# A change to a kernel

A Trainium2 kernel in Tile for eight cores. Each change is traced through the code before it is run; then its result is given, and at the end why.

## The inputs

From the reference program:

~~~python
D_MODEL = 1024
BATCH = 1
SEQ = 512
DEPTH = 1
CHUNK = 64
RMS_EPS = 1e-6
SSD_HEADS = 16
SSD_HEAD_DIM = 64
SSD_INNER = SSD_HEADS * SSD_HEAD_DIM
SSD_GROUPS = 2
SSD_STATE = 128
CONV_K = 4
CONV_DIM = SSD_INNER + 2 * SSD_GROUPS * SSD_STATE
ATTN_HEADS = 16
ATTN_KV_HEADS = 4
ATTN_HEAD_DIM = 64
ATTN_WIDTH = ATTN_HEADS * ATTN_HEAD_DIM
KV_WIDTH = ATTN_KV_HEADS * ATTN_HEAD_DIM
WINDOW = 128
WINDOW_CHUNKS = WINDOW // CHUNK
BAND = WINDOW_CHUNKS * CHUNK
N_BRANCH = 2
IN_SPLITS = (SSD_INNER, CONV_DIM, SSD_HEADS, ATTN_WIDTH, KV_WIDTH, KV_WIDTH, N_BRANCH * D_MODEL)
IN_WIDTH = SSD_INNER + CONV_DIM + SSD_HEADS + ATTN_WIDTH + 2 * KV_WIDTH + N_BRANCH * D_MODEL
N_EXPERTS = 64
TOP_K = 6
N_ROUTE_GROUPS = 8
TOPK_GROUPS = 4
EXPERT_FF = 256
SHARED_FF = 256
ROUTE_SCALE = 2.5
kernel_name = "hybrid_ssd_swa_moe_adaln_block"
~~~

The reference program's inputs, by name, type and shape, before any split over the cores:

~~~text
x: bfloat16 [1, 512, 1024]
c: bfloat16 [1, 1024]
ada_w: bfloat16 [1, 1024, 6144]
ada_b: bfloat16 [1, 6144]
norm1_g: bfloat16 [1, 1024]
w_in: bfloat16 [1, 1024, 6160]
conv_w: bfloat16 [1, 4, 1536]
conv_b: bfloat16 [1, 1536]
dt_bias: bfloat16 [1, 16]
a_log: bfloat16 [1, 16]
d_skip: bfloat16 [1, 16]
ssd_norm_g: bfloat16 [1, 1024]
attn_sinks: bfloat16 [1, 16]
w_branch_ssd: bfloat16 [1, 1024, 1024]
w_branch_attn: bfloat16 [1, 1024, 1024]
w_out: bfloat16 [1, 1024, 1024]
norm2_g: bfloat16 [1, 1024]
router_w: bfloat16 [1, 1024, 64]
router_bias: bfloat16 [1, 64]
exp_w_gate: bfloat16 [1, 64, 1024, 256]
exp_w_up: bfloat16 [1, 64, 1024, 256]
exp_w_down: bfloat16 [1, 64, 256, 1024]
sh_w_gate: bfloat16 [1, 1024, 256]
sh_w_up: bfloat16 [1, 1024, 256]
sh_w_down: bfloat16 [1, 256, 1024]
final_g: bfloat16 [1024]
~~~

## The kernel

This version passes the check below. Parts that the changes do not touch are left out, as marked.

~~~python
import ml_dtypes
import numpy as np
import concourse.bass as bass
import concourse.tile as tile
from concourse import mybir
F32 = mybir.dt.float32
BF = mybir.dt.bfloat16
ACT = mybir.ActivationFunctionType
ALU = mybir.AluOpType
AX = mybir.AxisListType
ALL8 = ("core_a", "core_b", "hbm")
GROUPS = [list(range(8))]
def input_shard_spec():
    return {
        "dt_bias": (None, ALL8),
        "a_log": (None, ALL8),
        "d_skip": (None, ALL8),
        "attn_sinks": (None, ALL8),
        "ssd_norm_g": (None, ALL8),
        "exp_w_gate": (None, ALL8, None, None),
        "exp_w_up": (None, ALL8, None, None),
        "exp_w_down": (None, ALL8, None, None),
    }
def _consts():
    o = np.arange(128)[:, None]
    n = np.arange(128)[None, :]
# ... lines 27 to 35 left out
    return c.astype(ml_dtypes.bfloat16)
def _consts2():
    c = np.zeros((128, 704), np.float32)
    o = np.arange(128)
    c[:, 0:512] = np.arange(512)[None, :]
    for j in range(4):
        for e in range(8):
            b = 512 + (j * 8 + e) * 6
            c[:, b] = o
            c[:, b + 1] = 128 * j
            c[:, b + 2] = 8 * (o % 64)
            c[:, b + 3] = 2 * j + o // 64
    return c
def _slopes():
    s = (2.0 ** (-8.0 * np.arange(1, 17) / 16)).astype(np.float32).reshape(8, 1, 2)
    return np.ascontiguousarray(np.broadcast_to(s, (8, 128, 2)))
class Mem:
    LIMIT = 207 * 1024
    def __init__(self, pool):
        self.pool, self.live, self.peak = pool, {}, 0
    def alloc(self, shape, dt, name, top=False):
# ... lines 57 to 71 left out
        t = self.pool.tile(list(shape), dt, name=name, tag=name, offset=off)
        self.live[name] = (off, n)
        t_name[id(t)] = (t, name)
        return t
    def free(self, *tiles):
        for t in tiles:
            del self.live[t_name.pop(id(t))[1]]
t_name = {}
def kernel(tc, ins, outs):
    nc = tc.nc
    out = outs[0]
    V, S, G, T = nc.vector, nc.scalar, nc.gpsimd, nc.tensor
# ... lines 84 to 89 left out
    with tc.sbuf_pool(name="sb", bufs=1) as sb, tc.psum_pool(name="ps", bufs=7) as psp, tc.psum_pool(name="psb", bufs=1) as psb, \
            tc.tile_pool(name="dr", bufs=1, space=bass.MemoryType.DRAM) as drp:
        cnt = [0]
        mem = Mem(sb)
        def st(shape, dt=F32, name=None, pool=None, top=False):
            cnt[0] += 1
            return mem.alloc(shape, dt, name or f"t{cnt[0]}", top)
        fr = mem.free
        def ps(shape=(128, 512), dt=F32):
            cnt[0] += 1
            return psp.tile(list(shape), dt, tag="ps", name=f"p{cnt[0]}")
        with tc.manual_schedule(engines={mybir.EngineType.PE, mybir.EngineType.Pool}):
# ... lines 102 to 106 left out
            V.memset(prow[1][:], 0.0)
            def rows_in(i, src, n, w=128):
                r = row[i]
                nc.scalar.dma_start(prow[i][r:r + n, 0:w], src)
                row[i] += n
                return r
            def after(inst, dep):
                tc.add_manual_dep(inst.ins, dep.ins.name, mybir.DependencyInfo(mybir.DependencyClass.Sync, mybir.DependencyReason.DATA), reason="load order")
                return inst
# ... lines 116 to 162 left out
            II = IIt[:]
# ... lines 164 to 175 left out
            prm = st([128, 32], F32, "prm")
            def prm_in(i, dst):
                p = ps((128, 32), BF)
                T.transpose(p[:], prow[i][:], idb[0:32, 0:32])
                V.tensor_copy(dst[:], p[:])
# ... lines 181 to 189 left out
            modall = st([128, 8, 6], F32, "modall")
            def ada(i0, i1):
                n_ = i1 - i0
                mod = st([128, n_], F32)
# ... lines 194 to 227 left out
            tc.add_manual_dep(V.tensor_scalar(rt[:], ss[:], 1.0 / 1024, 1e-6, ALU.mult, ALU.add).ins, a1.ins.name,
# ... lines 229 to 251 left out
            pb = psb.tile([128, 512], F32, name="pb")
            bias_ = st([128, 8], F32, "biasc")
            bi_n = [0]
            def proj(w, m):
                p = ps()
                i = bi_n[0]
                bi_n[0] += 1
                for k in range(8):
                    T.matmul(p[0:m, :], lhsT=w[:, k, :], rhs=hi[:, k, :], start=(k == 0), stop=False)
                    T.matmul(p[0:m, :], lhsT=w[:, k, :], rhs=lo[:, k, :], start=False, stop=(k == 7))
                for k in range(8):
                    T.matmul(pb[0:m, 2 * i:2 * i + 2], lhsT=w[:, k, :], rhs=shl[:, k, :], start=(k == 0), stop=(k == 7))
                V.tensor_reduce(bias_[0:m, i:i + 1], pb[0:m, 2 * i:2 * i + 2], AX.X, ALU.add)
                return p, bias_[:, i:i + 1]
            def conv(p, b, m, rw_, rb_, nm, pool=False):
                w4 = prm[0:m, rw_:rw_ + 4]
                ws = st([m, 1], F32)
# ... lines 269 to 310 left out
            bcd = drp.tile([8, 64, 512], F32, name="bcd")
# ... lines 312 to 315 left out
            BT = st([128, 512], F32, "BT")
            CT = st([128, 512], F32, "CT")
# ... lines 318 to 336 left out
            chain = [ct_in, ct_in]
            def load(dst, src):
                d = after(nc.sync.dma_start(dst, src), chain[-2])
                chain.append(d)
# ... lines 341 to 352 left out
            wex = []
            def load_expert(e):
                wgu = st([128, 8, 512], BF, f"wgu{e}", top=True)
                load(wgu[:, :, 0:256], ins["exp_w_gate"][0, e, :, :].rearrange("(p k) f -> p k f", k=8))
                load(wgu[:, :, 256:512], ins["exp_w_up"][0, e, :, :].rearrange("(p k) f -> p k f", k=8))
                wd = st([128, 2, 1024], BF, f"wd{e}", top=True)
                load(wd[:], ins["exp_w_down"][0, e, :, :].rearrange("(k p) d -> p k d", p=128))
                wex.append((wgu, wd))
# ... lines 361 to 438 left out
            V.tensor_copy(rows[:, 3, :], mod25[:, :, 3])
            rhl = st([128, 4, 2, 8], BF, "rhl")
            V.tensor_copy(rhl[:, :, 0, :], rows[:])
            V.tensor_tensor(rhl[:, :, 1, :], rows[:], rhl[:, :, 0, :], ALU.subtract)
            rexps = []
            for r, nm in enumerate(("g1b", "sh2b", "A2b", "g2b")):
                rexp = st([128, 2, 4, 2, 2, 32], BF, "rexp" + nm)
                for i in range(2):
                    for P in range(2):
                        G.tensor_copy(rexp[:, i, :, P, :, :], rhl[:, r, i, :].rearrange("p (h k) -> p k h", h=2).unsqueeze(3).broadcast_to([128, 4, 2, 32]))
                rexps.append(rexp)
            cw = st([128, 4, 8, 6], BF, "cw")
            G.tensor_copy(cw[:], cs2[:, 512:704].rearrange("p (j e c) -> p j e c", j=4, e=8))
            offs = [0, 512, 896, 1152]
            M = [st([128, 1280], F32, f"M{h}") for h in range(2)]
            for h in range(2):
                pa = ps()
                T.matmul(pa[:], lhsT=hsel[:, h, :], rhs=acs[:], start=True, stop=True)
                for i in range(4):
                    n, o = 512 - 128 * i, offs[i]
                    V.tensor_scalar(M[h][:, o:o + 128], pa[:, 128 * i:128 * i + 128], adt[:, i, h:h + 1], 0.0, ALU.subtract, ALU.min)
                    S.activation(M[h][:, o:o + 128], M[h][:, o:o + 128], ACT.Exp)
                    if i < 3:
                        S.activation(M[h][:, o + 128:o + n], pa[:, 128 * i + 128:512], ACT.Exp, bias=nas[:, i, h:h + 1])
            gts = st([128, 4, 256], F32, "gts")
            gcs = []
            def gate(g, w):
                p, b = proj(w, 128)
                V.tensor_scalar(bh[:, 1 + g:2 + g], b, 0.5, None, ALU.mult)
                gc = st([128, 512], F32, f"gc{g}")
                V.tensor_tensor(gc[:], p[:], rb[:], ALU.mult)
                S.activation(gc[:], gc[:], ACT.Tanh, scale=0.5, bias=bh[:, 1 + g:2 + g])
                gcs.append(gc)
                fr(w)
# ... lines 473 to 529 left out
            CB = st([128, 1280], F32, "CB")
# ... lines 531 to 544 left out
            PT = st([128, 4, 2, 256], F32, "PT")
# ... lines 546 to 581 left out
            S.activation(sndu[:, :, 0, :], ysv, ACT.Copy, scale=sng)
            V.scalar_tensor_tensor(sndu[:, :, 1, :], ysv, sng, sndu[:, :, 0, :], ALU.mult, ALU.subtract)
            nu = cc.remote_dma_broadcast_einops(rcvu[:], sndu[:], remote_sem=cc.sems[2], rearrange="R p S h q -> S p R h q")
            bc = []
            for rexp, nm in zip(rexps, ("g1b", "sh2b", "A2b", "g2b")):
                t = st([128, 512], F32, nm)
                p = ps()
                for kk in range(4):
                    for i in range(2):
                        T.matmul(p[:, 128 * kk:128 * kk + 128], lhsT=rexp[:, i, kk].rearrange("p P h r -> p (P h r)"), rhs=idb, start=(i == 0), stop=(i == 1))
                S.activation(t[:], p[:], ACT.Copy)
                bc.append(t)
            fr(*rexps)
            g1b, sh2b, A2b, g2b = bc
            sq = st([128, 512], F32, "sq")
            S.activation(sq[:], ysb[:], ACT.Square)
            cc.wait_inc(cc.sems[0], ng, acquire=[gr[0:64]])
            cc.wait_inc(cc.sems[1], na, acquire=[rcva[:]])
# ... lines 600 to 604 left out
            t2 = st([128, 512], F32, "t2")
            def branch(rc, w, r0, r1):
                p = ps()
                for r in range(r0, r1):
                    for i in range(2):
                        for n in range(2):
                            T.matmul(p[64 * n:64 * n + 64, :], lhsT=rc[:, r, i, :], rhs=w[:, r, 512 * n:512 * n + 512],
                                     start=(r == r0 and i == 0), stop=(r == r1 - 1 and i == 1), tile_position=(0, 64 * n))
                return p
# ... lines 614 to 631 left out
        with tc.manual_schedule(engines={mybir.EngineType.PE, mybir.EngineType.Pool}):
# ... lines 633 to 641 left out
            for c in range(2):
# ... lines 643 to 648 left out
                pk = pm[c][:, 0:256].rearrange("p (k n q) -> p k n q", k=2, n=2)
                S.activation(mT[:, 2 * c:2 * c + 2, :, 0, :], pk, ACT.Copy)
                V.tensor_tensor(mT[:, 2 * c:2 * c + 2, :, 1, :], pk, mT[:, 2 * c:2 * c + 2, :, 0, :], ALU.subtract)
            fr(t2, gr2, rcva, rcvu, wbs, wba, mg)
            p = ps()
            for k in range(8):
                kk, n = k // 2, k % 2
                for i in range(2):
                    for P in range(2):
                        for hh in range(2):
                            o = 64 * P + 32 * hh
                            T.matmul(p[o:o + 32, :], lhsT=mT[:, kk, n, i, 32 * P:32 * P + 32], rhs=wo[:, 4 * n + kk, 512 * hh:512 * hh + 512],
                                     start=(k == 0 and i == 0), stop=(k == 7 and i == 1), tile_position=(0, o))
            h2 = st([128, 512], F32, "h2")
            V.tensor_tensor(h2[:], p[:], g1b[:], ALU.mult)
            V.tensor_tensor(h2[:], h2[:], x_own[:], ALU.add)
            fr(wo, mT)
            junk2 = st([128, 512], BF, "junk2")
            def rnorm(src, np_, out_r):
                s2 = st([np_, 1], F32)
                S.activation(junk2[0:np_, :], src, ACT.Square, accum_out=s2[:])
                p = ps()
                T.matmul(p[0:np_, 0:1], lhsT=blk[0:np_, 0:np_], rhs=s2[:], start=True, stop=True)
                V.tensor_scalar(out_r, p[0:np_, 0:1], 1.0 / 1024, 1e-6, ALU.mult, ALU.add)
                G.tensor_tensor(out_r, out_r, mhalf[0:np_, 0:1], ALU.pow)
            r2 = st([128, 1], F32, "r2")
            rnorm(h2[:], 128, r2[:])
            ov = st([128, 4, 1024], BF, "ov")
            G.memset(ov[:], 0.0)
            n2 = st([128, 512], F32, "n2")
            V.scalar_tensor_tensor(n2[:], h2[:], r2[:], A2b[:], ALU.mult, ALU.mult)
            V.tensor_tensor(n2[:], n2[:], sh2b[:], ALU.add)
            n2b = st([128, 512], BF, "n2b")
            S.activation(n2b[:], n2[:], ACT.Copy)
            n2d = drp.tile([512, 1024], BF, name="n2d")
            n2v = n2d[:].rearrange("(R P r) (h c) -> P R r h c", R=8, P=2, h=2)
            ca = st([64, 8, 8], F32, "ca")
            xch = tc.collective(replica_groups=GROUPS, shared_outs=[n2d[:], ca[:]], sems=2)
            cc = xch.__enter__()
            n = 0
            for P in range(2):
                n += cc.remote_dma_broadcast_einops(n2v[P], n2b[64 * P:64 * P + 64, :], remote_sem=cc.sems[0], repeat="R (h r) c -> S R r h c", sizes={"h": 2})
            n2rows = n2d[:]
            p = ps()
            for kk in range(4):
                T.transpose(p[:, 128 * kk:128 * kk + 128], n2[:, 128 * kk:128 * kk + 128], ident)
            n2hl = st([128, 2, 8, 64], BF, "n2hl")
            for hh in range(2):
                pv = p[:].rearrange("p (k P h r) -> p k P h r", k=4, P=2, h=2)[:, :, :, hh, :]
                hv = n2hl[:, 0, 4 * hh:4 * hh + 4, :].rearrange("p k (P r) -> p k P r", P=2)
                S.activation(hv, pv, ACT.Copy)
                V.tensor_tensor(n2hl[:, 1, 4 * hh:4 * hh + 4, :].rearrange("p k (P r) -> p k P r", P=2), pv, hv, ALU.subtract)
            fr(g1b, sh2b, A2b, x_own)
            lg = ps()
            for k in range(8):
                for i in range(2):
                    T.matmul(lg[0:64, 0:64], lhsT=n2hl[:, i, k, :], rhs=rw[:, k, :], start=(k == 0 and i == 0), stop=(k == 7 and i == 1))
            scr = st([64, 64], F32, "scr")
            V.tensor_scalar(scr[:], lg[0:64, 0:64], -1.0, 80.0, ALU.mult, ALU.min)
            S.activation(scr[:], scr[:], ACT.Exp)
            V.tensor_scalar(scr[:], scr[:], 1.0, None, ALU.add)
            V.reciprocal(scr[:], scr[:])
            bi = st([64, 64], F32, "bi")
            V.tensor_tensor(bi[:], scr[:], rbb[:], ALU.add)
            t8 = st([64, 8, 8], F32, "t8")
            for g in range(8):
                V.max(t8[:, g, :], bi[:, 8 * g:8 * g + 8])
            gs = st([64, 8], F32, "gs")
            V.tensor_tensor(gs[:], t8[:, :, 0], t8[:, :, 1], ALU.add)
            gm = st([64, 8], F32, "gm")
            V.max(gm[:], gs[:])
            pen = st([64, 8], F32, "pen")
            V.tensor_scalar(pen[:], gs[:], gm[:, 3:4], 1.0, ALU.is_ge, ALU.subtract)
            V.tensor_scalar(pen[:], pen[:], 1e30, None, ALU.mult)
            V.tensor_tensor(bi[:].rearrange("p (g e) -> p g e", e=8), bi[:].rearrange("p (g e) -> p g e", e=8),
                            pen[:].unsqueeze(2).broadcast_to([64, 8, 8]), ALU.add)
            V.max(gm[:], bi[:])
            cmb = st([64, 64], F32, "cmb")
            wsum = st([64, 1], F32, "wsum")
            V.scalar_tensor_tensor(cmb[:], bi[:], gm[:, 5:6], scr[:], ALU.is_ge, ALU.mult, accum_out=wsum[:])
            V.reciprocal(wsum[:], wsum[:])
            V.tensor_scalar(cmb[:], cmb[:], wsum[:], 2.5, ALU.mult, ALU.mult)
            nca = cc.remote_dma_broadcast_einops(ca[:], cmb[:], remote_sem=cc.sems[1], rearrange="R q (S e) -> S q R e")
            cc.wait_inc(cc.sems[0], n, acquire=[n2d[:]])
            cc.wait_inc(cc.sems[1], nca, acquire=[ca[:]])
            xch.__exit__(None, None, None)
            p = ps()
            for k in range(8):
                T.matmul(p[0:64, :], lhsT=n2hl[:, 0, k, :], rhs=shg[:, k, :], start=(k == 0), stop=(k == 7))
            sh = st([64, 256], F32, "sh")
            S.activation(sh[:], p[0:64, 0:256], ACT.Silu)
            V.tensor_tensor(sh[:], sh[:], p[0:64, 256:512], ALU.mult)
            p = ps()
            for f in range(2):
                T.transpose(p[:, 64 * f:64 * f + 64], sh[:, 128 * f:128 * f + 128], ident[0:64, 0:64])
            shT = st([128, 2, 64], BF, "shT")
            V.tensor_copy(shT[:], p[:, 0:128].rearrange("p (f q) -> p f q", f=2))
            base = st([128, 512], F32, "base")
            p = ps()
            for f in range(2):
                for P in range(2):
                    for hh in range(2):
                        o = 64 * P + 32 * hh
                        T.matmul(p[o:o + 32, :], lhsT=shT[:, f, 32 * P:32 * P + 32], rhs=shd[:, f, 512 * hh:512 * hh + 512], start=(f == 0), stop=(f == 1), tile_position=(0, o))
            V.tensor_tensor(base[:], p[:], g2b[:], ALU.mult)
            V.tensor_tensor(base[:], base[:], h2[:], ALU.add)
            fr(shg, shd, n2hl, n2)
            for e in range(len(wex), 8):
                load_expert(e)
            cm = st([128, 4, 8], F32, "cm")
            V.tensor_copy(cm[0:64], ca[:, 0::2, :])
            V.tensor_copy(cm[64:128], ca[:, 1::2, :])
            mk = st([128, 5, 8], BF, "mk")
            pre = st([128, 5, 8], BF, "pre")
            V.memset(pre[:, 0, :], 0.0)
            V.tensor_scalar(mk[:, 0:4], cm[:], 0.0, None, ALU.is_gt)
            for j in range(4):
                V.tensor_tensor(pre[:, j + 1], pre[:, j], mk[:, j], ALU.add)
            p = ps()
            T.matmul(p[:, 0:40], lhsT=onesb[:], rhs=pre[:].rearrange("p j e -> p (j e)"), start=True, stop=False)
            T.matmul(p[:, 0:32], lhsT=trib, rhs=mk[:, 0:4].rearrange("p j e -> p (j e)"), start=False, stop=True)
            posm = st([128, 4, 8], F32, "posm")
            V.tensor_tensor(posm[:], p[:, 0:32].rearrange("p (j e) -> p j e", e=8), mk[:, 0:4], ALU.mult)
            cnt8 = st([128, 1], F32, "cnt8")
            V.tensor_reduce(cnt8[:], p[:, 32:40], AX.X, ALU.max)
            cnti = st([128, 1], mybir.dt.int32, "cnti")
            V.tensor_copy(cnti[:], cnt8[:])
            V.tensor_copy(cw[:, :, :, 4], cm[:])
            V.tensor_tensor(cw[:, :, :, 5], cm[:], cw[:, :, :, 4], ALU.subtract)
            oh = st([128, 8, 4, 128], BF, "oh")
            pi = ps()
            slot = st([128, 8, 3], F32, "slot")
            sloti = st([128, 8], mybir.dt.int32, "sloti")
            xg = []
            for e in range(8):
                for j in range(4):
                    V.tensor_scalar(oh[:, e, j, :], iotab, posm[:, j, e:e + 1], None, ALU.is_equal)
                for j in range(4):
                    T.matmul(pi[:, 6 * e:6 * e + 6], lhsT=oh[:, e, j, :], rhs=cw[:, j, e, :], start=(j == 0), stop=(j == 3))
                if e in (0, 2, 4, 7):
                    e0 = {0: 0, 2: 1, 4: 3, 7: 5}[e]
                    V.tensor_reduce(slot[:, e0:e + 1], pi[:, 6 * e0:6 * e + 6].rearrange("p (e c s) -> p e c s", c=3, s=2), AX.X, ALU.add)
                    V.tensor_copy(sloti[:, e0:e + 1], slot[:, e0:e + 1, 0])
                    for i in range(e0, e + 1):
                        t = st([128, 1024], BF, f"xg{i}")
                        G.indirect_dma_start(out=t[:], out_offset=None, in_=n2rows, in_offset=bass.IndirectOffsetOnAxis(ap=sloti[:, i:i + 1], axis=0))
                        xg.append(t)
            fr(oh)
            tc.no_sync_barrier()
            mv = nc.values_load(cnti[0:1, 0:1], min_val=0, max_val=512)
            with tc.If(mv > 128):
                co = st([128, 4, 8], F32, "co")
                V.scalar_tensor_tensor(co[:], posm[:], 128.5, cm[:], ALU.is_gt, ALU.mult)
                coT = st([8, 512], F32, "coT")
                nr = st([128, 4, 1024], BF, "nr")
                nc.sync.dma_start(nr[:], n2rows.rearrange("(j p) d -> p j d", p=128))
                p = ps()
                for j in range(4):
                    T.transpose(p[0:8, 128 * j:128 * j + 128], co[:, j, :], ident)
                V.tensor_copy(coT[:], p[0:8, :])
                nT = st([128, 8, 512], BF, "nT")
                for k in range(8):
                    p = ps(dt=BF)
                    for j in range(4):
                        T.transpose(p[:, 128 * j:128 * j + 128], nr[:, j, k:1024:8], idb)
                    V.tensor_copy(nT[:, k, :], p[:])
                fr(nr)
                sel8 = st([8, 8, 128], F32, "sel8")
                V.tensor_copy(sel8[:], ident[0:8, 0:8].unsqueeze(2).broadcast_to([8, 8, 128]))
                hids = [st([128, 2, 2, 512], BF, f"hid{i}") for i in range(4)]
                sg = st([128, 512], F32, "sg")
                for e in range(8):
                    wgu, wd = wex[e]
                    pc = ps()
                    T.matmul(pc[:], lhsT=sel8[:, e, :], rhs=coT[:], start=True, stop=True)
                    for f in range(2):
                        pg, pu = ps(), ps()
                        for k in range(8):
                            T.matmul(pg[:], lhsT=wgu[:, k, 128 * f:128 * f + 128], rhs=nT[:, k, :], start=(k == 0), stop=(k == 7))
                        for k in range(8):
                            T.matmul(pu[:], lhsT=wgu[:, k, 256 + 128 * f:256 + 128 * f + 128], rhs=nT[:, k, :], start=(k == 0), stop=(k == 7))
                        S.activation(sg[:], pg[:], ACT.Silu)
                        V.tensor_tensor(sg[:], sg[:], pu[:], ALU.mult)
                        V.tensor_tensor(hids[e // 2][:, e % 2, f, :].rearrange("p (q r) -> p r q", r=8), sg[:].rearrange("p (r q) -> p r q", r=8), pc[:].rearrange("p (r q) -> p r q", r=8), ALU.mult)
                for j in range(4):
                    for n in range(2):
                        p = ps()
                        for ef in range(16):
                            T.matmul(p[:], lhsT=hids[ef // 4][:, ef // 2 % 2, ef % 2, 128 * j:128 * j + 128], rhs=wex[ef // 2][1][:, ef % 2, 512 * n:512 * n + 512], start=(ef == 0), stop=(ef == 15))
                        V.tensor_copy(ov[:, j, 512 * n:512 * n + 512], p[:])
                fr(co, coT, nT, sel8, *hids, sg)
            Y, Se = [], []
            XT, HT = {}, {}
            def gather_t(e):
                XT[e] = st([128, 8, 128], BF, f"XT{e}")
                for i in range(2):
                    p = ps((128, 4, 128), BF)
                    for k in range(4):
                        T.transpose(p[:, k, :], xg[e][:, 4 * i + k:1024:8], idb)
                    if i:
                        S.activation(XT[e][:, 4:8], p[:], ACT.Copy)
                    else:
                        V.tensor_copy(XT[e][:, 0:4], p[:])
            def gate_up(e):
                p = ps()
                for k in range(8):
                    T.matmul(p[:], lhsT=XT[e][:, k, :], rhs=wex[e][0][:, k, :], start=(k == 0), stop=(k == 7))
                sg = st([128, 256], F32, f"sg{e}")
                S.activation(sg[:], p[:, 0:256], ACT.Silu)
                hd = st([128, 256], BF, f"hd{e}")
                V.tensor_tensor(hd[:], sg[:], p[:, 256:512], ALU.mult)
                HT[e] = (hd, sg)
                fr(XT[e], xg[e], wex[e][0])
            def down(e):
                hd, sg = HT[e]
                p = ps((128, 8, 128), BF)
                for f in range(2):
                    T.transpose(p[:, f, :], hd[:, 128 * f:128 * f + 128], idb)
                hT = st([128, 2, 128], BF, f"hT{e}")
                V.tensor_copy(hT[:], p[:, 0:2, :])
                y = st([128, 1024], BF, f"y{e}")
                for n in range(2):
                    p = ps()
                    for f in range(2):
                        T.matmul(p[:], lhsT=hT[:, f, :], rhs=wex[e][1][:, f, 512 * n:512 * n + 512], start=(f == 0), stop=(f == 1))
                    if n:
                        S.activation(y[:, 512:1024], p[:], ACT.Copy, scale=slot[:, e, 2:3])
                    else:
                        V.tensor_scalar(y[:, 0:512], p[:], slot[:, e, 2:3], None, ALU.mult)
                Y.append(y)
                fr(hd, sg, hT, wex[e][1])
            gather_t(0)
            gather_t(1)
            gate_up(0)
            for e in range(8):
                if e < 6:
                    gather_t(e + 2)
                if e < 7:
                    gate_up(e + 1)
                down(e)
                t = st([128, 512], BF, f"se{e}")
                V.tensor_scalar(t[:], iota5, slot[:, e, 1:2], None, ALU.is_equal)
                Se.append(t)
            part = st([128, 2, 2, 2, 512], BF, "part")
            m8 = st([128, 8, 512], BF, "m8")
            fo = st([128, 512], BF, "fo")
            foa = [st([64, 8, 512], BF, f"foa{P}") for P in range(2)]
            vv = st([64, 2, 512], F32, "vv")
            r3 = st([64, 2], F32, "r3")
            for P in range(2):
                for j in (2 * P, 2 * P + 1):
                    for n in range(2):
                        p = ps()
                        for e in range(8):
                            T.matmul(p[:], lhsT=Se[e][:, 128 * j:128 * j + 128], rhs=Y[e][:, 512 * n:512 * n + 512], start=(e == 0), stop=(e == 7))
                        V.tensor_tensor(part[:, P, n, j % 2, :], p[:], ov[:, j, 512 * n:512 * n + 512], ALU.add)
                mo = m8[64 * P:64 * P + 64]
                with tc.collective(replica_groups=GROUPS, shared_outs=[mo], sems=1) as cc:
# ... lines 907 to 929 left out
~~~

## The check

Each version is built for the chip and then run in the instruction-level simulator with its race detector on. The run must end, and the outputs must be finite and agree with the reference within bounds. A version can fail by a data race, a semaphore race, a deadlock, NaN or inf, wrong values, a read of memory that it has not written, or a refusal by the build. The simulator fills memory that was never written with NaN and refuses most reads of bytes that still belong to an earlier tile. Tile gives a tile its slot at its first write; tiles of one tag take their slots in the order in which the code first writes them, while other ready work may be reordered; a deadlock over slots is found when the kernel is built. The race detector takes semaphore waits and drains, with what follows from them, as order. Queue order serves between TensorE's matmuls and transposes, except in the row-tile case below; on another engine it does not order a compute instruction's write after an earlier compute instruction's read, whatever the distance. It also counts as data races, when nothing orders them, two engines on one PSUM bank and 32-partition quadrant, reads included; two matmuls from different row tiles of one tiling mode into one bank and quadrant; and two Pool instructions in which different Q7 cores both read or both write the same 16 partitions, the cores being counted from each operand's start partition. A wait on an engine's compute instruction covers its earlier compute instructions. Most reads of SBUF or PSUM bytes last written under another tensor's name are refused, padding included.

## Change 1, to the kernel above

~~~diff
--- before.py
+++ after.py
@@ -449,6 +449,13 @@
                 rexps.append(rexp)
             cw = st([128, 4, 8, 6], BF, "cw")
             G.tensor_copy(cw[:], cs2[:, 512:704].rearrange("p (j e c) -> p j e c", j=4, e=8))
+            rwn = st([128, 8, 64], BF, "rwn")
+            G.tensor_scalar(rwn[:], rw[:], -1.0, None, ALU.mult)
+            selr = st([128, 2, 64], F32, "selr")
+            for i in range(2):
+                G.tensor_copy(selr[:, i, :].rearrange("p (P r) -> p P r", P=2), blk.rearrange("p (P h r) -> p P h r", P=2, h=2)[:, :, 0, :])
+            rh2 = st([128, 2, 8, 64], BF, "rh2")
+            G.tensor_copy(rh2[:], rhl[:, 1].unsqueeze(3).broadcast_to([128, 2, 8, 64]))
             offs = [0, 512, 896, 1152]
             M = [st([128, 1280], F32, f"M{h}") for h in range(2)]
             for h in range(2):
@@ -593,6 +600,13 @@
                 bc.append(t)
             fr(*rexps)
             g1b, sh2b, A2b, g2b = bc
+            nrb = st([64, 64], F32, "nrb")
+            p = ps()
+            for k in range(8):
+                for i in range(2):
+                    T.matmul(p[0:64, 0:64], lhsT=rh2[:, i, k, :], rhs=rwn[:, k, :], start=(k == 0 and i == 0), stop=(k == 7 and i == 1))
+            S.activation(nrb[:], p[0:64, 0:64], ACT.Copy)
+            fr(rh2, rw)
             sq = st([128, 512], F32, "sq")
             S.activation(sq[:], ysb[:], ACT.Square)
             cc.wait_inc(cc.sems[0], ng, acquire=[gr[0:64]])
@@ -660,9 +674,15 @@
                             T.matmul(p[o:o + 32, :], lhsT=mT[:, kk, n, i, 32 * P:32 * P + 32], rhs=wo[:, 4 * n + kk, 512 * hh:512 * hh + 512],
                                      start=(k == 0 and i == 0), stop=(k == 7 and i == 1), tile_position=(0, o))
             h2 = st([128, 512], F32, "h2")
-            V.tensor_tensor(h2[:], p[:], g1b[:], ALU.mult)
-            V.tensor_tensor(h2[:], h2[:], x_own[:], ALU.add)
-            fr(wo, mT)
+            hA = st([128, 512], F32, "hA")
+            pm = [ps(), ps()]
+            for c in range(2):
+                sl = slice(256 * c, 256 * c + 256)
+                V.tensor_tensor(h2[:, sl], p[:, sl], g1b[:, sl], ALU.mult)
+                V.tensor_tensor(h2[:, sl], h2[:, sl], x_own[:, sl], ALU.add)
+                V.tensor_tensor(hA[:, sl], h2[:, sl], A2b[:, sl], ALU.mult)
+                for kk in (0, 1):
+                    T.transpose(pm[c][:, 128 * kk:128 * kk + 128], hA[:, 256 * c + 128 * kk:256 * c + 128 * kk + 128], ident)
             junk2 = st([128, 512], BF, "junk2")
             def rnorm(src, np_, out_r):
                 s2 = st([np_, 1], F32)
@@ -671,15 +691,21 @@
                 T.matmul(p[0:np_, 0:1], lhsT=blk[0:np_, 0:np_], rhs=s2[:], start=True, stop=True)
                 V.tensor_scalar(out_r, p[0:np_, 0:1], 1.0 / 1024, 1e-6, ALU.mult, ALU.add)
                 G.tensor_tensor(out_r, out_r, mhalf[0:np_, 0:1], ALU.pow)
-            r2 = st([128, 1], F32, "r2")
-            rnorm(h2[:], 128, r2[:])
-            ov = st([128, 4, 1024], BF, "ov")
-            G.memset(ov[:], 0.0)
-            n2 = st([128, 512], F32, "n2")
-            V.scalar_tensor_tensor(n2[:], h2[:], r2[:], A2b[:], ALU.mult, ALU.mult)
-            V.tensor_tensor(n2[:], n2[:], sh2b[:], ALU.add)
+            s2 = st([128, 1], F32, "s2")
+            S.activation(junk2[:], h2[:], ACT.Square, accum_out=s2[:])
+            n2hl = st([128, 2, 4, 2, 2, 32], BF, "n2hl")
+            for c in range(2):
+                hv = n2hl[:, 0, 2 * c:2 * c + 2].rearrange("p k P h r -> p (k P h r)")
+                S.activation(hv, pm[c][:, 0:256], ACT.Copy)
+                V.tensor_tensor(n2hl[:, 1, 2 * c:2 * c + 2].rearrange("p k P h r -> p (k P h r)"), pm[c][:, 0:256], hv, ALU.subtract)
+            p = ps()
+            T.matmul(p[:, 0:1], lhsT=blk, rhs=s2[:], start=True, stop=True)
+            T.matmul(p[:, 1:2], lhsT=selr[:].rearrange("p i q -> p (i q)"), rhs=s2[:], start=True, stop=True)
+            rr = st([128, 2], F32, "rr")
+            V.tensor_scalar(rr[:], p[:, 0:2], 1.0 / 1024, 1e-6, ALU.mult, ALU.add)
+            G.tensor_tensor(rr[:], rr[:], mhalf[:, 0:2], ALU.pow)
             n2b = st([128, 512], BF, "n2b")
-            S.activation(n2b[:], n2[:], ACT.Copy)
+            V.scalar_tensor_tensor(n2b[:], hA[:], rr[:, 0:1], sh2b[:], ALU.mult, ALU.add)
             n2d = drp.tile([512, 1024], BF, name="n2d")
             n2v = n2d[:].rearrange("(R P r) (h c) -> P R r h c", R=8, P=2, h=2)
             ca = st([64, 8, 8], F32, "ca")
@@ -689,27 +715,25 @@
             for P in range(2):
                 n += cc.remote_dma_broadcast_einops(n2v[P], n2b[64 * P:64 * P + 64, :], remote_sem=cc.sems[0], repeat="R (h r) c -> S R r h c", sizes={"h": 2})
             n2rows = n2d[:]
-            p = ps()
+            lg = ps()
             for kk in range(4):
-                T.transpose(p[:, 128 * kk:128 * kk + 128], n2[:, 128 * kk:128 * kk + 128], ident)
-            n2hl = st([128, 2, 8, 64], BF, "n2hl")
-            for hh in range(2):
-                pv = p[:].rearrange("p (k P h r) -> p k P h r", k=4, P=2, h=2)[:, :, :, hh, :]
-                hv = n2hl[:, 0, 4 * hh:4 * hh + 4, :].rearrange("p k (P r) -> p k P r", P=2)
-                S.activation(hv, pv, ACT.Copy)
-                V.tensor_tensor(n2hl[:, 1, 4 * hh:4 * hh + 4, :].rearrange("p k (P r) -> p k P r", P=2), pv, hv, ALU.subtract)
-            fr(g1b, sh2b, A2b, x_own)
-            lg = ps()
-            for k in range(8):
                 for i in range(2):
-                    T.matmul(lg[0:64, 0:64], lhsT=n2hl[:, i, k, :], rhs=rw[:, k, :], start=(k == 0 and i == 0), stop=(k == 7 and i == 1))
+                    for hh in range(2):
+                        T.matmul(lg[0:64, 0:64], lhsT=n2hl[:, i, kk, :, hh, :], rhs=rwn[:, 4 * hh + kk, :], start=(kk == 0 and i == 0 and hh == 0), stop=(kk == 3 and i == 1 and hh == 1))
             scr = st([64, 64], F32, "scr")
-            V.tensor_scalar(scr[:], lg[0:64, 0:64], -1.0, 80.0, ALU.mult, ALU.min)
+            V.scalar_tensor_tensor(scr[:], lg[0:64, 0:64], rr[0:64, 1:2], nrb[:], ALU.mult, ALU.add)
+            V.tensor_scalar(scr[:], scr[:], 80.0, None, ALU.min)
             S.activation(scr[:], scr[:], ACT.Exp)
             V.tensor_scalar(scr[:], scr[:], 1.0, None, ALU.add)
             V.reciprocal(scr[:], scr[:])
             bi = st([64, 64], F32, "bi")
             V.tensor_tensor(bi[:], scr[:], rbb[:], ALU.add)
+            n2T = st([128, 4, 2, 2, 32], BF, "n2T")
+            p = ps((128, 4, 128), BF)
+            for kk in range(4):
+                T.transpose(p[:, kk, :], n2b[:, 128 * kk:128 * kk + 128], idb)
+            S.activation(n2T[:].rearrange("p k P h r -> p (k P h r)"), p[:].rearrange("p k c -> p (k c)"), ACT.Copy)
+            fr(g1b, sh2b, A2b, x_own)
             t8 = st([64, 8, 8], F32, "t8")
             for g in range(8):
                 V.max(t8[:, g, :], bi[:, 8 * g:8 * g + 8])
@@ -718,8 +742,7 @@
             gm = st([64, 8], F32, "gm")
             V.max(gm[:], gs[:])
             pen = st([64, 8], F32, "pen")
-            V.tensor_scalar(pen[:], gs[:], gm[:, 3:4], 1.0, ALU.is_ge, ALU.subtract)
-            V.tensor_scalar(pen[:], pen[:], 1e30, None, ALU.mult)
+            V.tensor_scalar(pen[:], gs[:], gm[:, 3:4], -1e30, ALU.is_lt, ALU.mult)
             V.tensor_tensor(bi[:].rearrange("p (g e) -> p g e", e=8), bi[:].rearrange("p (g e) -> p g e", e=8),
                             pen[:].unsqueeze(2).broadcast_to([64, 8, 8]), ALU.add)
             V.max(gm[:], bi[:])
@@ -730,11 +753,14 @@
             V.tensor_scalar(cmb[:], cmb[:], wsum[:], 2.5, ALU.mult, ALU.mult)
             nca = cc.remote_dma_broadcast_einops(ca[:], cmb[:], remote_sem=cc.sems[1], rearrange="R q (S e) -> S q R e")
             cc.wait_inc(cc.sems[0], n, acquire=[n2d[:]])
+            n2s = st([128, 4, 1024], BF, "n2s")
+            for i in range(2):
+                nc.sync.dma_start(n2s[:, 2 * i:2 * i + 2], n2rows.rearrange("(j p) d -> p j d", p=128)[:, 2 * i:2 * i + 2])
             cc.wait_inc(cc.sems[1], nca, acquire=[ca[:]])
             xch.__exit__(None, None, None)
             p = ps()
             for k in range(8):
-                T.matmul(p[0:64, :], lhsT=n2hl[:, 0, k, :], rhs=shg[:, k, :], start=(k == 0), stop=(k == 7))
+                T.matmul(p[0:64, :], lhsT=n2T[:, k % 4, :, k // 4, :], rhs=shg[:, k, :], start=(k == 0), stop=(k == 7))
             sh = st([64, 256], F32, "sh")
             S.activation(sh[:], p[0:64, 0:256], ACT.Silu)
             V.tensor_tensor(sh[:], sh[:], p[0:64, 256:512], ALU.mult)
@@ -752,93 +778,85 @@
                         T.matmul(p[o:o + 32, :], lhsT=shT[:, f, 32 * P:32 * P + 32], rhs=shd[:, f, 512 * hh:512 * hh + 512], start=(f == 0), stop=(f == 1), tile_position=(0, o))
             V.tensor_tensor(base[:], p[:], g2b[:], ALU.mult)
             V.tensor_tensor(base[:], base[:], h2[:], ALU.add)
-            fr(shg, shd, n2hl, n2)
+            fr(shg, shd, n2hl, n2b, n2T, hA)
             for e in range(len(wex), 8):
                 load_expert(e)
+            mk = st([128, 4, 8], BF, "mk")
+            V.tensor_scalar(mk[0:64], ca[:, 0::2, :], 0.0, None, ALU.is_gt)
+            V.tensor_scalar(mk[64:128], ca[:, 1::2, :], 0.0, None, ALU.is_gt)
+            mkf = mk[:].rearrange("p j e -> p (j e)")
+            p = ps()
+            T.matmul(p[:, 0:32], lhsT=trib, rhs=mkf, start=True, stop=False)
+            for j in range(1, 4):
+                T.matmul(p[:, 8 * j:32], lhsT=onesb[:], rhs=mkf[:, 0:32 - 8 * j], start=False, stop=(j == 3))
+            for j in range(4):
+                T.matmul(p[:, 32:40], lhsT=onesb[:], rhs=mk[:, j], start=(j == 0), stop=(j == 3))
+            pcnt = p[:, 32:40]
+            posm = st([128, 4, 8], F32, "posm")
+            V.tensor_tensor(posm[:], p[:, 0:32].rearrange("p (j e) -> p j e", e=8), mk[:], ALU.mult)
             cm = st([128, 4, 8], F32, "cm")
-            V.tensor_copy(cm[0:64], ca[:, 0::2, :])
-            V.tensor_copy(cm[64:128], ca[:, 1::2, :])
-            mk = st([128, 5, 8], BF, "mk")
-            pre = st([128, 5, 8], BF, "pre")
-            V.memset(pre[:, 0, :], 0.0)
-            V.tensor_scalar(mk[:, 0:4], cm[:], 0.0, None, ALU.is_gt)
-            for j in range(4):
-                V.tensor_tensor(pre[:, j + 1], pre[:, j], mk[:, j], ALU.add)
-            p = ps()
-            T.matmul(p[:, 0:40], lhsT=onesb[:], rhs=pre[:].rearrange("p j e -> p (j e)"), start=True, stop=False)
-            T.matmul(p[:, 0:32], lhsT=trib, rhs=mk[:, 0:4].rearrange("p j e -> p (j e)"), start=False, stop=True)
-            posm = st([128, 4, 8], F32, "posm")
-            V.tensor_tensor(posm[:], p[:, 0:32].rearrange("p (j e) -> p j e", e=8), mk[:, 0:4], ALU.mult)
-            cnt8 = st([128, 1], F32, "cnt8")
-            V.tensor_reduce(cnt8[:], p[:, 32:40], AX.X, ALU.max)
-            cnti = st([128, 1], mybir.dt.int32, "cnti")
-            V.tensor_copy(cnti[:], cnt8[:])
-            V.tensor_copy(cw[:, :, :, 4], cm[:])
-            V.tensor_tensor(cw[:, :, :, 5], cm[:], cw[:, :, :, 4], ALU.subtract)
+            S.activation(cm[0:64], ca[:, 0::2, :], ACT.Copy)
+            S.activation(cm[64:128], ca[:, 1::2, :], ACT.Copy)
             oh = st([128, 8, 4, 128], BF, "oh")
             pi = ps()
             slot = st([128, 8, 3], F32, "slot")
             sloti = st([128, 8], mybir.dt.int32, "sloti")
-            xg = []
-            for e in range(8):
+            xg, XT = {}, {}
+            def onehot(e):
                 for j in range(4):
                     V.tensor_scalar(oh[:, e, j, :], iotab, posm[:, j, e:e + 1], None, ALU.is_equal)
+            def index(e):
                 for j in range(4):
                     T.matmul(pi[:, 6 * e:6 * e + 6], lhsT=oh[:, e, j, :], rhs=cw[:, j, e, :], start=(j == 0), stop=(j == 3))
-                if e in (0, 2, 4, 7):
-                    e0 = {0: 0, 2: 1, 4: 3, 7: 5}[e]
-                    V.tensor_reduce(slot[:, e0:e + 1], pi[:, 6 * e0:6 * e + 6].rearrange("p (e c s) -> p e c s", c=3, s=2), AX.X, ALU.add)
-                    V.tensor_copy(sloti[:, e0:e + 1], slot[:, e0:e + 1, 0])
-                    for i in range(e0, e + 1):
-                        t = st([128, 1024], BF, f"xg{i}")
-                        G.indirect_dma_start(out=t[:], out_offset=None, in_=n2rows, in_offset=bass.IndirectOffsetOnAxis(ap=sloti[:, i:i + 1], axis=0))
-                        xg.append(t)
+            def fetch(e0, e1):
+                V.tensor_reduce(slot[:, e0:e1], pi[:, 6 * e0:6 * e1].rearrange("p (e c s) -> p e c s", c=3, s=2), AX.X, ALU.add)
+                if e0 < 2:
+                    return
+                V.tensor_copy(sloti[:, e0:e1], slot[:, e0:e1, 0])
+                for i in range(e0, e1):
+                    xg[i] = st([128, 1024], BF, f"xg{i}")
+                    G.indirect_dma_start(out=xg[i][:], out_offset=None, in_=n2rows, in_offset=bass.IndirectOffsetOnAxis(ap=sloti[:, i:i + 1], axis=0))
+            def gather_mm(e):
+                XT[e] = st([128, 8, 128], BF, f"XT{e}")
+                for i in range(2):
+                    p = ps((128, 4, 128))
+                    for k in range(4):
+                        for j in range(4):
+                            T.matmul(p[:, k, :], lhsT=n2s[:, j, 4 * i + k:1024:8], rhs=oh[:, e, j, :], start=(j == 0), stop=(j == 3))
+                    if i:
+                        S.activation(XT[e][:, 4:8], p[:], ACT.Copy)
+                    else:
+                        V.tensor_copy(XT[e][:, 0:4], p[:])
+            onehot(0)
+            V.tensor_copy(cw[:, :, :, 4], cm[:])
+            V.tensor_tensor(cw[:, :, :, 5], cm[:], cw[:, :, :, 4], ALU.subtract)
+            onehot(2)
+            gather_mm(0)
+            index(2)
+            fetch(2, 3)
+            onehot(1)
+            onehot(3)
+            gather_mm(1)
+            index(3)
+            fetch(3, 4)
+            for e in range(4, 8):
+                onehot(e)
+                index(e)
+                if e % 2:
+                    fetch(e - 1, e + 1)
+            index(0)
+            index(1)
+            fetch(0, 2)
+            cnti = st([128, 9], mybir.dt.int32, "cnti")
+            cntf = st([128, 9], F32, "cntf")
+            V.tensor_copy(cntf[:, 0:8], pcnt)
+            V.tensor_reduce(cntf[:, 8:9], cntf[:, 0:8], AX.X, ALU.max)
+            V.tensor_copy(cnti[:], cntf[:])
             fr(oh)
-            tc.no_sync_barrier()
-            mv = nc.values_load(cnti[0:1, 0:1], min_val=0, max_val=512)
-            with tc.If(mv > 128):
-                co = st([128, 4, 8], F32, "co")
-                V.scalar_tensor_tensor(co[:], posm[:], 128.5, cm[:], ALU.is_gt, ALU.mult)
-                coT = st([8, 512], F32, "coT")
-                nr = st([128, 4, 1024], BF, "nr")
-                nc.sync.dma_start(nr[:], n2rows.rearrange("(j p) d -> p j d", p=128))
-                p = ps()
-                for j in range(4):
-                    T.transpose(p[0:8, 128 * j:128 * j + 128], co[:, j, :], ident)
-                V.tensor_copy(coT[:], p[0:8, :])
-                nT = st([128, 8, 512], BF, "nT")
-                for k in range(8):
-                    p = ps(dt=BF)
-                    for j in range(4):
-                        T.transpose(p[:, 128 * j:128 * j + 128], nr[:, j, k:1024:8], idb)
-                    V.tensor_copy(nT[:, k, :], p[:])
-                fr(nr)
-                sel8 = st([8, 8, 128], F32, "sel8")
-                V.tensor_copy(sel8[:], ident[0:8, 0:8].unsqueeze(2).broadcast_to([8, 8, 128]))
-                hids = [st([128, 2, 2, 512], BF, f"hid{i}") for i in range(4)]
-                sg = st([128, 512], F32, "sg")
-                for e in range(8):
-                    wgu, wd = wex[e]
-                    pc = ps()
-                    T.matmul(pc[:], lhsT=sel8[:, e, :], rhs=coT[:], start=True, stop=True)
-                    for f in range(2):
-                        pg, pu = ps(), ps()
-                        for k in range(8):
-                            T.matmul(pg[:], lhsT=wgu[:, k, 128 * f:128 * f + 128], rhs=nT[:, k, :], start=(k == 0), stop=(k == 7))
-                        for k in range(8):
-                            T.matmul(pu[:], lhsT=wgu[:, k, 256 + 128 * f:256 + 128 * f + 128], rhs=nT[:, k, :], start=(k == 0), stop=(k == 7))
-                        S.activation(sg[:], pg[:], ACT.Silu)
-                        V.tensor_tensor(sg[:], sg[:], pu[:], ALU.mult)
-                        V.tensor_tensor(hids[e // 2][:, e % 2, f, :].rearrange("p (q r) -> p r q", r=8), sg[:].rearrange("p (r q) -> p r q", r=8), pc[:].rearrange("p (r q) -> p r q", r=8), ALU.mult)
-                for j in range(4):
-                    for n in range(2):
-                        p = ps()
-                        for ef in range(16):
-                            T.matmul(p[:], lhsT=hids[ef // 4][:, ef // 2 % 2, ef % 2, 128 * j:128 * j + 128], rhs=wex[ef // 2][1][:, ef % 2, 512 * n:512 * n + 512], start=(ef == 0), stop=(ef == 15))
-                        V.tensor_copy(ov[:, j, 512 * n:512 * n + 512], p[:])
-                fr(co, coT, nT, sel8, *hids, sg)
+            ov = st([128, 4, 1024], BF, "ov")
+            G.memset(ov[:], 0.0)
             Y, Se = [], []
-            XT, HT = {}, {}
+            HT = {}
             def gather_t(e):
                 XT[e] = st([128, 8, 128], BF, f"XT{e}")
                 for i in range(2):
@@ -858,7 +876,9 @@
                 hd = st([128, 256], BF, f"hd{e}")
                 V.tensor_tensor(hd[:], sg[:], p[:, 256:512], ALU.mult)
                 HT[e] = (hd, sg)
-                fr(XT[e], xg[e], wex[e][0])
+                fr(XT[e])
+                if e > 1:
+                    fr(xg[e])
             def down(e):
                 hd, sg = HT[e]
                 p = ps((128, 8, 128), BF)
@@ -876,10 +896,9 @@
                     else:
                         V.tensor_scalar(y[:, 0:512], p[:], slot[:, e, 2:3], None, ALU.mult)
                 Y.append(y)
-                fr(hd, sg, hT, wex[e][1])
-            gather_t(0)
-            gather_t(1)
+                fr(hd, sg, hT)
             gate_up(0)
+            mv = nc.values_load(cnti[0:1, 8:9], min_val=0, max_val=512)
             for e in range(8):
                 if e < 6:
                     gather_t(e + 2)
@@ -889,6 +908,49 @@
                 t = st([128, 512], BF, f"se{e}")
                 V.tensor_scalar(t[:], iota5, slot[:, e, 1:2], None, ALU.is_equal)
                 Se.append(t)
+            tc.no_sync_barrier()
+            with tc.If(mv > 128):
+                co = st([128, 4, 8], F32, "co")
+                V.scalar_tensor_tensor(co[:], posm[:], 128.5, cm[:], ALU.is_gt, ALU.mult)
+                coT = st([8, 512], F32, "coT")
+                p = ps()
+                for j in range(4):
+                    T.transpose(p[0:8, 128 * j:128 * j + 128], co[:, j, :], ident)
+                V.tensor_copy(coT[:], p[0:8, :])
+                nT = st([128, 8, 512], BF, "nT")
+                for k in range(8):
+                    p = ps(dt=BF)
+                    for j in range(4):
+                        T.transpose(p[:, 128 * j:128 * j + 128], n2s[:, j, k:1024:8], idb)
+                    V.tensor_copy(nT[:, k, :], p[:])
+                sel8 = st([8, 8, 128], F32, "sel8")
+                V.tensor_copy(sel8[:], ident[0:8, 0:8].unsqueeze(2).broadcast_to([8, 8, 128]))
+                hid = st([128, 2, 512], BF, "hid")
+                sgo = st([128, 512], F32, "sgo")
+                for e in range(8):
+                    tc.no_sync_barrier()
+                    me = nc.values_load(cnti[0:1, e:e + 1], min_val=0, max_val=512)
+                    with tc.If(me > 128):
+                        wgu, wd = wex[e]
+                        pc = ps()
+                        T.matmul(pc[:], lhsT=sel8[:, e, :], rhs=coT[:], start=True, stop=True)
+                        for f in range(2):
+                            pg, pu = ps(), ps()
+                            for k in range(8):
+                                T.matmul(pg[:], lhsT=wgu[:, k, 128 * f:128 * f + 128], rhs=nT[:, k, :], start=(k == 0), stop=(k == 7))
+                            for k in range(8):
+                                T.matmul(pu[:], lhsT=wgu[:, k, 256 + 128 * f:256 + 128 * f + 128], rhs=nT[:, k, :], start=(k == 0), stop=(k == 7))
+                            S.activation(sgo[:], pg[:], ACT.Silu)
+                            V.tensor_tensor(sgo[:], sgo[:], pu[:], ALU.mult)
+                            V.tensor_tensor(hid[:, f, :], sgo[:], pc[:], ALU.mult)
+                        for j in range(4):
+                            for n in range(2):
+                                p = ps()
+                                for f in range(2):
+                                    T.matmul(p[:], lhsT=hid[:, f, 128 * j:128 * j + 128], rhs=wd[:, f, 512 * n:512 * n + 512], start=(f == 0), stop=(f == 1))
+                                V.tensor_tensor(ov[:, j, 512 * n:512 * n + 512], ov[:, j, 512 * n:512 * n + 512], p[:], ALU.add)
+                fr(co, coT, nT, sel8, hid, sgo)
+            fr(n2s)
             part = st([128, 2, 2, 2, 512], BF, "part")
             m8 = st([128, 8, 512], BF, "m8")
             fo = st([128, 512], BF, "fo")
~~~

### Trace

1. Hunks in order.
- Setup: `rwn`, `selr`, `rh2`, made on Pool.
- `nrb`: 16 matmuls into a "ps" tile, ScalarE copy, `fr(rh2, rw)`.
- `h2` by halves, `hA = h2*A2b`, four transposes into `pm[0]`, `pm[1]`; `fr(wo, mT)` goes.
- Norm: `s2`, `n2hl` from `hA`, `rr` [128,2]; `n2b` formed directly.
- Router: logits from `n2hl`, `rr[0:64, 1:2]` and `nrb`; `n2T`; new `pen`.
- `n2s` load between the two waits; shared expert reads `n2T`.
- `mk`, prefix and counts by matmul; `cm` on ScalarE; `onehot`, `index`, `fetch`, `gather_mm`; `cnti` [128,9].
- Expert loop before the `If`; weights no longer freed; overflow block rewritten with one `If` per expert; `fr(n2s)`.

2. Do the early Pool copies have sources? `rw` and `blk` are written in lines left out. `rhl[:, 1]` is written by the two VectorE lines just above and is the "sh2b" row of the list. `rh2` index k is the column index that `rexp` splits as `(h k)`, so k = 4h+kk. `rwn[:, k]` uses the same index. All 64 rows of the product equal minus sh2·rw, which is what `nrb` needs. Sources and indices agree.

3. Is the norm factored correctly? Row o of `hA` is 64P+32h+r. `selr` takes `blk` column 64P+r for q = 32P+r, twice, so `p[0:64, 1]` holds the token total in q order, provided `blk` sums the two halves as the old `rnorm` used it. `rr[:, 0]` serves the 128-row order. Then `lg*rr + nrb` is minus the old logits, clamped at 80 as before. `mhalf[:, 0:2]` needs two columns; its shape is in a line left out.

4. Are the transposed operands ordered correctly? The four transposes fill two 256-column tiles; with c=0, kk=0,1 and c=1, kk=2,3 they cover `n2hl` chunks 0 to 3. `n2hl[:, i, kk, :, hh, :]` picks P and r in q order for half hh, matched to `rwn[:, 4*hh + kk]`; the last trip is kk=3, hh=1, block 7. The 64 columns are two runs of 32, later dims stepping inside a partition, which the Trainium skill's SBUF page allows. `n2T` is the same with k%4 and k//4.

5. Does the second `start=True` in one bank destroy a sum? In the `rr` tile, column 0 is complete before column 1 starts. In the count tile, `p[:, 32:40]` starts after `p[:, 0:32]` stopped. The Trainium skill's PSUM page says that a first matmul clears bits, not data, so the finished columns survive.

6. Are the prefix counts right? For j=1 the rhs is `mkf[:, 0:24]` onto columns 8:32; j=2 is 0:16 onto 16:32; j=3 is 0:8 onto 24:32. Block 3 therefore gets trib·mk3 plus all of mk2, mk1 and mk0. This equals the old `pre` sum, and columns 32:40 sum all four blocks.

7. Can the "ps" slots run out while `pcnt` and `pi` stay alive? First writes run: count tile, two of `gather_mm(0)`, `pi`, two of `gather_mm(1)`. That is six of seven slots. `gate_up(0)` takes the seventh; the `cntf` and last `slot` reads need only matmuls ahead of it on PE. No cycle appears.

8. Does every expert get its input? `gather_mm` fills XT 0 and 1 from `n2s` with features 4i+k stepping 8, as `gather_t` does. `fetch` covers 2, 3, 4-5 and 6-7 with row numbers; `fetch(0, 2)` returns after writing `slot`. Thus `slot` is complete for 0 to 7, and `xg[e]` is freed only for e>1. Empty slots are zero columns of `oh` and have zero weight.

9. Is `n2s` loaded too early? `wait_inc(cc.sems[0], n, acquire=[n2d[:]])` precedes both loads, and the two halves cover j 0:2 and 2:4. The matmuls read the tile that those DMAs write, so Tile has the dependency.

10. Does space hold? Kept weights are 8×12288 = 98304 bytes; late tiles (Y 16384, Se 8192, ov, part and m8 8192 each, foa 16384, vv 4096, fo 1024) bring 168960; unfreed `wo` (at least 16384) and `mT` 2048 bring about 187392 of 211968. The constants are partly left out, so the total cannot be formed.

11. Does the overflow block keep the output's row order? `cw` holds o, 128j, 8*(o%64) and 2j+o//64. So `slot[:, e, 1]` is 8q+R for source core R and row q, and `Se` puts Y at column 8q+R. Row p of block j in `part` is therefore position 128j+p = 8q+R.

12. `n2s` row 128j+p is n2d row 64R+q, and `nT` and `coT` columns follow it. The old line wrote `hids[...].rearrange("p (q r) -> p r q", r=8)` from `"p (r q) -> p r q"`, moving column 64R+q to 8q+R. The new line is `V.tensor_tensor(hid[:, f, :], sgo[:], pc[:], ALU.mult)`, with no move.

13. Is the move made later? `lhsT=hid[:, f, 128*j:128*j + 128]` takes consecutive columns, and the add goes to `ov[:, j, ...]` row by row; then `part` adds `ov[:, j]`. Take R=1, q=0: hid column 64 lands at output position 64, which belongs to q=8, R=0, while its right position is 1. Position 511 (q=63, R=7) maps to itself, and position 0 too; nearly every other overflow row goes to another token. No printed line undoes it.

14. When does this show? `me > 128` must hold for some expert, with 512 tokens, six choices and 64 experts, so 48 tokens on average. A shift `sh2b` common to all tokens skews the logits one way, which makes counts above 128 plausible. The input scale is not printed. Without overflow `ov` stays at its memset zero and the defect is silent.

15. Do the nested `If` blocks add ordering trouble? `hid` and `sgo` are single tiles whose reads and writes Tile tracks; `ov` is memset on Pool before its first add. `wex[e]` is no longer freed, so late weight reads are backed. `n2b`, read by the broadcast, is now freed after `xch.__exit__`; whether that exit covers the outgoing read is not printed.

16. Weighing: the ordinary path traces clean, with `mhalf`'s width, space and the `n2b` free unseen. The certain code fault is the lost permutation in the overflow path, giving finite but misplaced expert output whenever an expert exceeds 128 tokens. The forecast is wrong values, with a pass possible if no drawn input overflows.

Verdict before the run: it gives wrong values (chance of passing: 36 in 100).

### Result

The version was refused by the build.

~~~text
AssertionError: matmul: the stationary operand (lhsT) lowers to [[1024, 128], [64, 2], [1, 32]], which must be a [K, M] pattern with exactly one free dimension (got 3 dims including the partition dim); slice or rearrange lhsT so its free dims merge (the compiler back end: "RHS AP can only have one free dimension")
~~~

## Trying a fix

The message refuses a matmul whose stationary pattern is [[1024, 128], [64, 2], [1, 32]]. A row of 1024 elements is `n2hl`, 2·4·2·2·32, so the line is the `lg` matmul with `lhsT=n2hl[:, i, kk, :, hh, :]`. In the order k P h r, fixing hh leaves P with step 64 over runs of 32, which cannot merge. Trace step 4 had accepted those two runs. `lhsT=n2T[:, k % 4, :, k // 4, :]` repeats the slip with rows of 512. Both tiles need P and r adjacent, so h moves outward when they are written; k and P merge there, leaving three free dims. Splitting each matmul would instead multiply instructions. The patch also mends the `hid` write that trace steps 12 and 13 found: its columns 64R+q must move to 8q+R.

~~~diff
--- before.py
+++ after.py
@@ -694,9 +694,10 @@
             s2 = st([128, 1], F32, "s2")
             S.activation(junk2[:], h2[:], ACT.Square, accum_out=s2[:])
-            n2hl = st([128, 2, 4, 2, 2, 32], BF, "n2hl")
+            n2hl = st([128, 2, 2, 8, 32], BF, "n2hl")
             for c in range(2):
-                hv = n2hl[:, 0, 2 * c:2 * c + 2].rearrange("p k P h r -> p (k P h r)")
-                S.activation(hv, pm[c][:, 0:256], ACT.Copy)
-                V.tensor_tensor(n2hl[:, 1, 2 * c:2 * c + 2].rearrange("p k P h r -> p (k P h r)"), pm[c][:, 0:256], hv, ALU.subtract)
+                pv = pm[c][:, 0:256].rearrange("p (m h r) -> p m h r", h=2, r=32)
+                hv = n2hl[:, 0, :, 4 * c:4 * c + 4, :].rearrange("p h m r -> p m h r")
+                S.activation(hv, pv, ACT.Copy)
+                V.tensor_tensor(n2hl[:, 1, :, 4 * c:4 * c + 4, :].rearrange("p h m r -> p m h r"), pv, hv, ALU.subtract)
             p = ps()
             T.matmul(p[:, 0:1], lhsT=blk, rhs=s2[:], start=True, stop=True)
@@ -720,5 +721,5 @@
                 for i in range(2):
                     for hh in range(2):
-                        T.matmul(lg[0:64, 0:64], lhsT=n2hl[:, i, kk, :, hh, :], rhs=rwn[:, 4 * hh + kk, :], start=(kk == 0 and i == 0 and hh == 0), stop=(kk == 3 and i == 1 and hh == 1))
+                        T.matmul(lg[0:64, 0:64], lhsT=n2hl[:, i, hh, 2 * kk:2 * kk + 2, :].rearrange("p P r -> p (P r)"), rhs=rwn[:, 4 * hh + kk, :], start=(kk == 0 and i == 0 and hh == 0), stop=(kk == 3 and i == 1 and hh == 1))
             scr = st([64, 64], F32, "scr")
             V.scalar_tensor_tensor(scr[:], lg[0:64, 0:64], rr[0:64, 1:2], nrb[:], ALU.mult, ALU.add)
@@ -729,9 +730,9 @@
             bi = st([64, 64], F32, "bi")
             V.tensor_tensor(bi[:], scr[:], rbb[:], ALU.add)
-            n2T = st([128, 4, 2, 2, 32], BF, "n2T")
+            n2T = st([128, 2, 8, 32], BF, "n2T")
             p = ps((128, 4, 128), BF)
             for kk in range(4):
                 T.transpose(p[:, kk, :], n2b[:, 128 * kk:128 * kk + 128], idb)
-            S.activation(n2T[:].rearrange("p k P h r -> p (k P h r)"), p[:].rearrange("p k c -> p (k c)"), ACT.Copy)
+            S.activation(n2T[:].rearrange("p h m r -> p m h r"), p[:].rearrange("p k c -> p (k c)").rearrange("p (m h r) -> p m h r", h=2, r=32), ACT.Copy)
             fr(g1b, sh2b, A2b, x_own)
             t8 = st([64, 8, 8], F32, "t8")
@@ -761,5 +762,5 @@
             p = ps()
             for k in range(8):
-                T.matmul(p[0:64, :], lhsT=n2T[:, k % 4, :, k // 4, :], rhs=shg[:, k, :], start=(k == 0), stop=(k == 7))
+                T.matmul(p[0:64, :], lhsT=n2T[:, k // 4, 2 * (k % 4):2 * (k % 4) + 2, :].rearrange("p P r -> p (P r)"), rhs=shg[:, k, :], start=(k == 0), stop=(k == 7))
             sh = st([64, 256], F32, "sh")
             S.activation(sh[:], p[0:64, 0:256], ACT.Silu)
@@ -943,5 +944,5 @@
                             S.activation(sgo[:], pg[:], ACT.Silu)
                             V.tensor_tensor(sgo[:], sgo[:], pu[:], ALU.mult)
-                            V.tensor_tensor(hid[:, f, :], sgo[:], pc[:], ALU.mult)
+                            V.tensor_tensor(hid[:, f, :].rearrange("p (q r) -> p r q", r=8), sgo[:].rearrange("p (r q) -> p r q", r=8), pc[:].rearrange("p (r q) -> p r q", r=8), ALU.mult)
                         for j in range(4):
                             for n in range(2):
~~~

Both stationary operands become 64 consecutive elements in q order, and tile sizes stay 1024 and 512 elements. The writes use three free dims in matching m, h, r order. The overflow product regains the old permutation. The build stopped early, so everything after the `lg` matmul is untested: space with `wo` and `mT` kept, the register loaded before the expert loop, and the nested `If` blocks. Those hidden risks weigh more than the patch itself. Chance of passing: 62 in 100.

The patched version was refused by the build.

~~~text
RuntimeError: no room for foa1 8192: [(0, 256, 'onesb'), (256, 256, 'prow0'), (512, 256, 'prow1'), (768, 1920, 'kc'), (2688, 128, 'rows'), (2816, 128, 'rhl'), (2944, 256, 'nrb'), (3200, 32, 'rg'), (3232, 2048, 'h2'), (5280, 64, 'mk'), (5344, 128, 'posm'), (5472, 128, 'cm'), (5600, 96, 'slot'), (5696, 32, 'sloti'), (5728, 64, 'cnti'), (5792, 64, 'cntf'), (5856, 1024, 'se0'), (7328, 1024, 'junk2'), (8352, 32, 's2'), (8384, 32, 'rr'), (8416, 256, 'ca'), (8672, 256, 'scr'), (8928, 256, 'bi'), (9184, 32, 'gs'), (9216, 32, 'gm'), (9248, 32, 'pen'), (9280, 32, 'wsum'), (9344, 32, 'ssq'), (9376, 1024, 'se7'), (10400, 256, 't8'), (10656, 256, 'cmb'), (11136, 384, 'cw'), (11520, 1024, 'rwn'), (12544, 512, 'selr'), (13056, 1024, 'se1'), (14080, 32, 'mx'), (14112, 32, 'nmx'), (14144, 32, 'es'), (14176, 32, 'sm'), (14208, 64, 'rsq'), (14272, 256, 'shT'), (14976, 32, 't82'), (15008, 32, 't83'), (15040, 32, 'bkv'), (15072, 32, 'dsk'), (15104, 32, 'snk'), (15136, 32, 'bq'), (15168, 64, 'adt'), (15232, 32, 'nas'), (15264, 32, 'dth'), (15296, 32, 'bh'), (15328, 32, 't108'), (15360, 128, 't110'), (1548
~~~

### A second try, on top of the first

The first fault is gone: the build passed both `lhsT` patterns and traced the expert loop and the overflow block. The space fault that it hid now shows. The message finds no room for `foa1`, 8192 bytes; its list is cut at "(1548". The change removed `wex[e][0]` and `wex[e][1]` from the frees in `gate_up` and `down`, because the overflow block after the loop may still read them. It put no free in their place, so 8·(8192+4096) = 98304 bytes stay held while `part`, `m8`, `fo`, `foa0` and `foa1` are placed. The last printed readers of the weights lie in that block. A repair has to release them after it, beside `fr(n2s)`. Freeing `wo` and `mT` would give only about 18432 bytes, which later small tiles may split; the weights give far more and keep every earlier offset.

~~~diff
--- before.py
+++ after.py
@@ -953,4 +953,6 @@
                 fr(co, coT, nT, sel8, hid, sgo)
             fr(n2s)
+            for wgu, wd in wex:
+                fr(wgu, wd)
             part = st([128, 2, 2, 2, 512], BF, "part")
             m8 = st([128, 8, 512], BF, "m8")
~~~

With 98304 bytes released, `foa1`, `vv` and whatever the left-out lines add should fit, and nothing placed earlier moves. New tiles over the weights wait for their last use, which lies before them in program order. The remaining risks are faults that the build had not reached: a race or deadlock around the nested `If` blocks, the register loaded before the loop, the `n2b` free, and values. Chance of passing: 66 in 100.

The patched version passed the check.

The run confirms both refusals gone and the whole version passing in the simulator; it was not run on a chip. Both faults are cured, with the new layouts and kept weights intact. The copies now write in strided order. The `hid` permutation was never tested alone, so the pass does not prove it. Freeing `wo` and `mT` after `h2` is another place, untried; their "18432 bytes" guesses at `wo`'s left-out shape.

## Why change 1 failed

The deciding rule comes from the build's message: a stationary operand is a [K, M] pattern with exactly one free dimension. Before the change the reordering was done in the copy out of PSUM, so `n2hl[:, i, k, :]` was one run of 64, and the shared expert read that same tile.

The second rule is the allocator's: a tile needs one free gap of its whole size among the tiles still live. Before the change the overflow block ran ahead of the expert loop, so `gate_up` and `down` could free each expert's weights at their last use, before `foa` was placed. Once a later block reads them, the free has to move behind it rather than vanish.

On a chip. The build refuses this version, so no program exists and nothing reaches a chip.

On a chip. The build refuses this version, so no program exists and nothing reaches a chip.

The trace in hindsight. Step 4 reached the failing operand and passed it: "The 64 columns are two runs of 32, later dims stepping inside a partition, which the Trainium skill's SBUF page allows." That page settles where an operand's later dims land; the limit on the stationary operand is a separate matter, and permission was assumed.

The printed code gave a warning. The older layout kept every `n2hl` slice contiguous, and `rexp[:, i, kk]` was merged with `"p P h r -> p (P h r)"` before use as `lhsT`.

Step 10 had the right ingredients for the second refusal, the kept weights and the unfreed `wo` and `mT`, but stopped at a total that left-out lines kept open. The question it left unasked needs no total: after the overflow block, who still reads the weights? No printed line does.

The permutation in steps 11 to 13 recounts correctly. The patched version restores it, and the pass does not show that the check exposes it. Step 16 ranked a fault conditional on `me > 128` first, although a build refusal precedes any run, and its "the ordinary path traces clean" is false: the refused matmul is on that path.

To carry over. When a change moves a reordering out of a copy and into a matmul's `lhsT` slice, write out that slice's [step, count] pairs and check that everything after the partition dim merges into one free dimension. When it moves a tile's last reader later, move its free behind that reader instead of dropping it.
